# A change to a kernel

A Trainium2 kernel in Tile. Each change is traced through the code before it is run; then its result is given, and at the end why.

## The inputs

From the reference program:

~~~python
D_MODEL = 1024
BATCH = 1
SEQ = 1024
DEPTH = 2
GRID_W = 64
CTX_LEN = 256
MLA_HEADS = 8
MLA_NOPE_DIM = 64
MLA_ROPE_DIM = 32
MLA_V_DIM = 64
MLA_Q_RANK = 256
MLA_KV_RANK = 128
MLA_QK_DIM = MLA_NOPE_DIM + MLA_ROPE_DIM
GDN_HEADS = 4
GDN_HEAD_DIM = 128
GDN_WIDTH = GDN_HEADS * GDN_HEAD_DIM
GDN_CONV = 5
GDN_CHUNK = 64
N_DIR = 2
D_MIX = MLA_HEADS * MLA_V_DIM + GDN_WIDTH
D_FF = 4 * D_MODEL
ROPE_THETA = 10000.0
NORM_EPS = 1e-6
Q_BLOCK = 128
IN_SIZES = (MLA_Q_RANK, MLA_KV_RANK, MLA_ROPE_DIM, 3 * GDN_WIDTH, GDN_WIDTH, N_DIR * GDN_HEADS, N_DIR * GDN_HEADS)
D_IN = MLA_Q_RANK + MLA_KV_RANK + MLA_ROPE_DIM + 4 * GDN_WIDTH + 2 * N_DIR * GDN_HEADS
kernel_name = "hybrid_mla_gdn_prefix_dit"
_drawn_inputs = setup_inputs
def setup_inputs(seed: int = 0) -> dict:
    key = jax.random.key(seed)
    ks = jax.random.split(key, 24)
    f32 = jnp.float32
    L = DEPTH
    def nrm(k, shape, scale):
        return jax.random.normal(k, shape, f32) * scale
    def gain(k, shape):
        return 1.0 + 0.02 * jax.random.normal(k, shape, f32)
    dt = jnp.exp(jax.random.uniform(ks[14], (L, N_DIR, GDN_HEADS), f32, math.log(1e-3), math.log(1e-1)))
    return {
        "x": nrm(ks[0], (BATCH, SEQ, D_MODEL), 1.0),
        "c": nrm(ks[1], (BATCH, D_MODEL), 1.0),
        "ctx": nrm(ks[2], (BATCH, CTX_LEN, D_MODEL), 1.0),
        "c_ctx": nrm(ks[3], (D_MODEL,), 1.0),
        "w_ada": nrm(ks[4], (L, D_MODEL, 6 * D_MODEL), 0.5 * D_MODEL ** -0.5),
        "b_ada": nrm(ks[5], (L, 6 * D_MODEL), 0.01),
        "norm1_g": gain(ks[6], (L, D_MODEL)),
        "w_in": nrm(ks[7], (L, D_MODEL, D_IN), D_MODEL ** -0.5),
        "q_a_g": gain(ks[8], (L, MLA_Q_RANK)),
        "w_q_b": nrm(ks[9], (L, MLA_Q_RANK, MLA_HEADS * MLA_QK_DIM), MLA_Q_RANK ** -0.5),
        "kv_a_g": gain(ks[10], (L, MLA_KV_RANK)),
        "w_kv_b": nrm(ks[11], (L, MLA_KV_RANK, MLA_HEADS * (MLA_NOPE_DIM + MLA_V_DIM)), MLA_KV_RANK ** -0.5),
        "conv_w": nrm(ks[12], (L, GDN_CONV, 3 * GDN_WIDTH), GDN_CONV ** -0.5),
        "a_log": jnp.log(jax.random.uniform(ks[13], (L, N_DIR, GDN_HEADS), f32, 1.0, 16.0)),
        "dt_bias": dt + jnp.log(-jnp.expm1(-dt)),
        "gdn_norm_g": gain(ks[15], (L, GDN_HEAD_DIM)),
        "w_out": nrm(ks[16], (L, D_MIX, D_MODEL), D_MIX ** -0.5),
        "norm2_g": gain(ks[17], (L, D_MODEL)),
        "w_ff1": nrm(ks[18], (L, D_MODEL, D_FF), D_MODEL ** -0.5),
        "w_ff2": nrm(ks[19], (L, D_FF, D_MODEL), D_FF ** -0.5),
        "final_norm_g": gain(ks[20], (D_MODEL,)),
    }
def setup_inputs(seed=0):
    import zlib
    import numpy as np
    out = dict(_drawn_inputs(seed))
    spreads = {}
    factors = {'ctx': 3.812,
     'c_ctx': 2.847,
     'norm1_g': 8.0,
     'q_a_g': 8.0,
     'kv_a_g': 8.0,
     'gdn_norm_g': 8.0,
     'norm2_g': 4.438,
     'final_norm_g': 2.942}
    for name, (base, spread) in spreads.items():
        noise = np.random.default_rng([zlib.crc32(name.encode()), seed]).standard_normal(out[name].shape)
        drawn = base * np.exp(spread * noise) if base else spread * noise
        out[name] = __import__('jax').numpy.asarray(drawn.astype(out[name].dtype))
    for name, factor in factors.items():
        out[name] = (out[name] * factor).astype(out[name].dtype)
    return out
~~~

## The kernel

This version passes the check below. Parts that the changes do not touch are left out, as marked.

~~~python
from contextlib import ExitStack
import numpy as np
import concourse.bass as bass
import concourse.tile as tile
from concourse import mybir
F32 = mybir.dt.float32
F32R = mybir.dt.float32r
BF16 = mybir.dt.bfloat16
AF = mybir.ActivationFunctionType
ALU = mybir.AluOpType
AX = mybir.AxisListType
PSUM = bass.MemoryType.PSUM
DRAM = bass.MemoryType.DRAM
P = 128
D = 1024
NCTX = 256
NLAT = 1024
NT = NCTX + NLAT
NTT = NT // P
# ... lines 20 to 22 left out
H_A = 8
DQK = 96
# ... lines 25 to 27 left out
BLOCKS = [(0, 256), (256, 512), (768, 512)]
# ... lines 29 to 39 left out
SM_SCALE = DQK ** -0.5
# ... lines 41 to 62 left out
def host_layout(inp):
    a = {k: np.asarray(v) for k, v in inp.items()}
    o = {}
    o["xT"] = np.concatenate([a["ctx"][0], a["x"][0]], 0).T.reshape(KD, P, NT).transpose(1, 0, 2)
# ... lines 67 to 81 left out
    wq = a["w_q_b"].reshape(L, 256, H_A, DQK)
    nope = wq[..., :64].reshape(L, 256, 512)
    pe = wq[..., 64:].reshape(L, 256, H_A, 2, 16).transpose(0, 1, 3, 2, 4)
    wq = np.concatenate([nope, pe.reshape(L, 256, 256)], -1)
    o["w_qb"] = wq.reshape(L, 2, P, QB).transpose(0, 2, 1, 3).reshape(L, P, 2 * QB)
    wk = a["w_kv_b"].reshape(L, P, H_A, 128)
# ... lines 88 to 99 left out
class K:
# ... lines 101 to 110 left out
    def run(self):
        nc, io = self.nc, self.io
        with ExitStack() as es:
            self.cst = cst = es.enter_context(self.pool("cst"))
            self.dr = es.enter_context(self.tc.tile_pool(name="dr", bufs=1, space=DRAM))
# ... lines 116 to 141 left out
    def start(self, mmp, pjp, tpp, stp):
        nc, io, cst = self.nc, self.io, self.cst
        with ExitStack() as es:
            sp = es.enter_context(self.pool("start", side=self.osd))
            xt = [sp.tile([P, KD, n], F32, name=f"xt{b}") for b, (_, n) in enumerate(BLOCKS)]
# ... lines 147 to 158 left out
            def xload(b, k):
                t0, n = BLOCKS[b]
                nc.sync.dma_start(xt[b][:, k:k + 4, :], io["xT"][:, k:k + 4, t0:t0 + n])
# ... lines 162 to 165 left out
            for j in range(KD):
# ... lines 167 to 174 left out
                with self.tc.issue_after(ld.ins):
                    for nm, *a in behind[j]:
                        todo[nm](*a)
# ... lines 178 to 191 left out
            nc.scalar.copy(scr, ps[0:16, 0:P])
            nc.sync.dma_start(self.scd.rearrange("v (j p) -> j v p", p=P), scr)
            pa = pjp.tile([P, 16, 2], F32, tag="pj", name="pa")
            with self.hp_():
                for i in range(4):
                    rs = sp.tile([2, 512], F32, tag="rows", name="rows", bufs=2)
                    (nc.vector.tensor_copy if i % 2 else nc.scalar.copy)(rs, rows[i][0:2, :])
                    for j in range(4):
                        nc.tensor.transpose(pa[:, 4 * i + j, :], rs[:, j * P:(j + 1) * P], self.ident[0:2, 0:2])
                nc.vector.tensor_tensor(mod[:, :, :16], pa.rearrange("p m v -> p v m"),
                                        self.bada[0][:, :16].unsqueeze(1).to_broadcast([P, 2, 16]), op=ALU.add)
# ... lines 203 to 217 left out
            for d in range(2):
# ... lines 219 to 223 left out
                self.bigb.append(t.unsqueeze(1).to_broadcast([P, H_G, P]))
            self.w0 = w
    def ada_tile(self, l, m, vs, sp, width, other=()):
        nc = self.nc
        for i in range(D // width):
            s = slice(i * width, (i + 1) * width)
# ... lines 230 to 243 left out
        to = self.mod[l][v][:, m:m + 8]
# ... lines 245 to 257 left out
    def wload(self, src):
        nc = self.nc
        hi = self.wp.tile([P, D], F32R, tag="whi", name="whi", bufs=self.wbufs)
        lo = self.wp.tile([P, D], F32R, tag="wlo", name="wlo", bufs=self.wbufs)
        n = src.shape[-1]
        raw = self.wp.tile([P, D], F32, tag="wraw", name="wraw", bufs=2)
        nc.sync.dma_start(raw[:, :n], src)
        with self.hp_():
            nc.scalar.copy(hi[:, :n], raw[:, :n])
            nc.gpsimd.tensor_tensor(lo[:, :n], raw[:, :n], hi[:, :n].bitcast(F32), op=ALU.subtract)
        return hi, lo
    def mm3(self, ps, lh, ll, rh, rl, start, stop, then=lambda i: None):
        mm = self.nc.tensor.matmul
        then(mm(ps, lhsT=lh, rhs=rh, start=start, stop=False))
        then(mm(ps, lhsT=lh, rhs=rl, start=False, stop=False))
        then(mm(ps, lhsT=ll, rhs=rh, start=False, stop=stop))
    def rstat(self, sq, n, denom, stp, rbp=None):
# ... lines 275 to 277 left out
        for i in range(nt):
            for j, s in enumerate(sq):
# ... lines 280 to 285 left out
        rb = (rbp or stp).tile([P, 512], F32, tag="pj" if rbp else "st", name="rb")
        for i in range(nt):
            nc.tensor.matmul(rb[:, i * P:(i + 1) * P], lhsT=r2[:, i:i + 1].to_broadcast([P, P]), rhs=self.ident,
                             start=True, stop=True)
        return rb
    def norm_mod(self, xs, rb, b, l, which, pool):
# ... lines 292 to 297 left out
        for k in range(KD):
            t = pool.tile([P, 512], F32, tag="nt", name="nt", bufs=3)
            nc.vector.scalar_tensor_tensor(t[:, :n], xs[k], gs[:, k:k + 1], rb[:, :n], op0=ALU.mult, op1=ALU.mult)
            hi = self.hp[b].tile([P, n], F32R, tag=f"hh{b}_{k}", name="hh")
            lo = self.hp[b].tile([P, n], F32R, tag=f"hl{b}_{k}", name="hl")
            if k % 2 == 0:
                nc.scalar.activation(hi, t[:, :n], AF.Identity, bias=sh[:, k:k + 1])
                nc.vector.scalar_tensor_tensor(lo, t[:, :n], sh[:, k:k + 1], hi.bitcast(F32),
                                               op0=ALU.add, op1=ALU.subtract)
            else:
                nc.scalar.activation(t[:, :n], t[:, :n], AF.Identity, bias=sh[:, k:k + 1])
                nc.scalar.copy(hi, t[:, :n])
                nc.gpsimd.tensor_tensor(lo, t[:, :n], hi.bitcast(F32), op=ALU.subtract)
            res.append((hi, lo))
        return res
    def stage1(self, l, last):
        nc, io, dr = self.nc, self.io, self.dr
        es = ExitStack()
        mmp = es.enter_context(self.pool(f"mm1_{l}", space=PSUM, bufs=2))
        pjp = es.enter_context(self.pool(f"pj1_{l}", space=PSUM, bufs=2))
        tpp = es.enter_context(self.pool(f"tp1_{l}", space=PSUM, bufs=3))
        stp = es.enter_context(self.pool(f"st1_{l}", space=PSUM, bufs=1))
        if l == 0:
            self.start(mmp, pjp, tpp, stp)
        self.sv = ExitStack()
        sv = self.sv.enter_context(self.pool(f"sv_{l}", side=self.osd))
        ea = ExitStack()
        sa = ea.enter_context(self.pool(f"s1a_{l}", side=self.osd))
        lat = [1, 2]
        allb = [0, 1, 2]
        qb = lat if last else allb
        def dtile(name, shape):
            return dr.tile(shape, F32, name=f"{name}_{l}")
        self.kTd = dtile("kTd", [NTT, P, H_G, P])
        self.qTd = dtile("qTd", [NTT, P, H_G, P])
# ... lines 333 to 341 stand in the diff
        cw = sa.tile([P, 60], F32, name="cw")
        nc.sync.dma_start(cw, io["conv_w"][l])
        raws = []
        for i in range(2):
            r = sa.tile([P, 1288], F32, name=f"craw{i}")
            nc.gpsimd.memset(r[:, 0:2], 0.0)
            nc.gpsimd.memset(r[:, 258:262], 0.0)
            nc.gpsimd.memset(r[:, 1286:1288], 0.0)
            raws.append(r)
        kvr = {(b, 0): sa.tile([P, BLOCKS[b][1]], F32, name=f"kvr{b}") for b in allb}
        self.ssk = self.small.tile([P, NTT, H_G], F32, tag="ssk", name="ssk")
        self.ssq = self.small.tile([P, NTT, H_G], F32, tag="ssq", name="ssq")
        def weight(m):
            return self.w0.pop(m) if m in self.w0 else self.wload(io["w_in"][l, m])
        def product(w, b, ps=None):
            n = BLOCKS[b][1]
            if ps is None:
                ps = mmp.tile([P, 512], F32, tag="mm", name="mm")
            for k in range(KD):
                s = slice(k * P, (k + 1) * P)
                self.mm3(ps[:, :n], w[0][:, s], w[1][:, s], *self.h[b][k], k == 0, k == KD - 1)
            return ps
        def mtile(m, blocks):
            w = weight(m)
            for b in blocks:
                yield b, BLOCKS[b][1], product(w, b)
        nconv = [0]
        def conv_in(r, b, n, ps):
            o = 2 if b == 0 else BLOCKS[b][0] - 256 + 262
            with self.hp_():
                nc.scalar.copy(r[:, o:o + n], ps[:, :n])
        def conv_tile(m, blocks, it=None):
            r = raws[nconv[0] % 2]
# ... lines 375 to 385 left out
            for c0 in range(o0, 1284, 428):
                c1 = min(c0 + 428, 1284)
                th = sa.tile([P, 428], F32, tag="cth", name="cth", bufs=2)
                nc.scalar.activation(th[:, :c1 - c0], acc[:, c0:c1], AF.Tanh, scale=0.5)
                nc.vector.scalar_tensor_tensor(acc[:, c0:c1], th[:, :c1 - c0], 1.0, acc[:, c0:c1],
# ... lines 391 to 395 left out
        def to_dram_T(dst, o, h, first):
            if first:
                nc.sync.dma_start(dst[0:2, :, h, :].rearrange("t p c -> p t c"),
                                  o[:, 0:256].rearrange("p (t c) -> p t c", c=P))
            nc.sync.dma_start(dst[2:NTT, :, h, :].rearrange("t p c -> p t c"),
                              o[:, 260:1284].rearrange("p (t c) -> p t c", c=P))
        groups = [range(0, 2), range(2, 6), range(6, 10)]
        def transposed(o, h, kind):
            for g in groups:
                if kind == "q" and last and g[0] == 0:
                    continue
                ps = tpp.tile([P, 4, P], F32, tag="tp", name="tp")
                for i, t in enumerate(g):
                    nc.tensor.transpose(ps[:, i, :], tok(o, t), self.ident)
                ng = len(g)
                if kind in "kq":
                    ss = self.ssk if kind == "k" else self.ssq
                    for i, t in enumerate(g):
                        j = sa.tile([P, P], F32, tag="junk", name="junk", bufs=2)
                        nc.scalar.activation(j, ps[:, i, :], AF.Square, accum_out=ss[:, t, h:h + 1])
                if kind in "kv":
                    e = sa.tile([P, 4, P], F32, tag="tev", name="tev", bufs=2)
                    if kind == "k":
                        nc.scalar.copy(e[:, :ng], ps[:, :ng])
                    else:
                        nc.vector.tensor_tensor(
                            e[:, :ng], ps[:, :ng], self.ivk[:, g[0]:g[0] + ng, h:h + 1].to_broadcast([P, ng, P]),
                            op=ALU.mult)
                    d = self.ktd if kind == "k" else self.vtd
                    nc.sync.dma_start(d[g[0]:g[0] + ng, :, h, :].rearrange("t p c -> p t c"), e[:, :ng])
        def keys(h, it=None):
            o = conv_tile(4 + h, allb, it)
            to_dram_T(self.kTd, o, h, True)
# ... lines 429 to 434 stand in the diff
            pss += [tpp.tile([P, 512], F32, tag="tp", name="mm") for _ in range(3)]
            for b in allb:
                n = BLOCKS[b][1]
                ps = pss[0] if b == 0 else pss[2 * b - 1]
                yield b, n, product(w[0], b, ps)
                ps = pss[0][:, 256:] if b == 0 else pss[2 * b]
                product(w[1], b, ps)
                with self.hp_():
                    nc.scalar.copy(kvr[b, 0], ps[:, :n])
        keys(0, first())
        qr = {}
        def low(i):
            for b, n, ps in mtile(14 + i, qb):
                self.low_in(qr, b, i, 14 + i, ps, lr)
        for x in SEQ:
            if x < 4:
                keys(x)
            elif x < 6:
                low(x - 4)
            elif x == 6:
                self.kv_proj(l, kvr, lr, pjp, stp)
            else:
                self.q_proj(l, qr, lr, pjp, stp)
        el.close()
        eb = ExitStack()
        sb = eb.enter_context(self.pool(f"s1b_{l}", side=self.osd))
        ed = ExitStack()
        sd = ed.enter_context(self.pool(f"s1d_{l}", side=self.osd))
        self.kpe(l, mtile(12, allb), sd, tpp)
        self.gates(l, stp)
        for h in range(H_G):
            o = conv_tile(h, qb)
# ... lines 467 to 472 left out
        pr.solve(0, sv)
# ... lines 474 to 476 left out
        pr.solve(1, sv)
        pr.solve(2, sv)
        def gate(h):
            for b, n, ps in mtile(16 + h, qb):
                t0 = BLOCKS[b][0]
                z = sb.tile([P, 512], F32, tag="z", name="z", bufs=2)
                zc = sb.tile([P, 512], F32, tag="zc", name="zc", bufs=1)
                with self.hp_():
                    nc.scalar.copy(zc[:, :n], ps[:, :n])
                nc.scalar.activation(z[:, :n], zc[:, :n], AF.Tanh, scale=0.5)
                nc.vector.scalar_tensor_tensor(z[:, :n], z[:, :n], 1.0, zc[:, :n], op0=ALU.add, op1=ALU.mult)
                nc.sync.dma_start(self.gzd[:, h, t0:t0 + n], z[:, :n])
        for h in range(H_G):
            transposed(conv_tile(8 + h, allb), h, "v")
            if h:
                gate(h - 1)
        gate(H_G - 1)
        self.prepd = pr
        eb.close()
        ea.close()
        es.close()
        self.ws.close()
    def kpe(self, l, it, sp, tpp):
        nc = self.nc
        def c(name, dt=F32):
            tag = {"abT": "G", "kp": "dec", "rope": "pk", "sw": "pq"}[name]
            return sp.tile([P, 512], dt, tag=tag, name=name, bufs=2)
        R1, R2 = slice(64, 80), slice(96, 112)
        tp = tpp.tile([P, 512], F32, tag="tp", name="abp")
        for b, n, ps in it:
            t0 = BLOCKS[b][0]
            ab = c("abT")
            nc.scalar.copy(ab[0:16, :n], ps[0:16, :n])
            for i in range(n // P):
                t = t0 // P + i
                nc.tensor.transpose(tp[:, t * 16:(t + 1) * 16], ab[0:16, i * P:(i + 1) * P], self.ident[:16, :16])
            kp = c("kp")
            if b == 0:
                nc.scalar.copy(kp[64:112, :n], ps[64:112, :n])
            else:
                cos, sin = self.load_rope(lambda: c("rope"), b)
                sw = c("sw")
                for r, q, op in ((R1, R2, ALU.subtract), (R2, R1, ALU.add)):
# ... lines 520 to 528 stand in the diff
        r = []
        t0 = BLOCKS[b][0] - NCTX
        for i in range(2):
            t = new()
            self.nc.sync.dma_start(t, self.io["rope"][:, i, t0:t0 + 512])
            r.append(t)
        return r
    def gates(self, l, stp):
        nc, io, sm = self.nc, self.io, self.small
        sh = [P, 2, NTT, H_G]
        def new(nm):
            return sm.tile(sh, F32, tag=nm, name=nm)
        al = sm.tile([P, 8], F32, tag="al", name="al")
        dt = sm.tile([P, 8], F32, tag="dt", name="dt")
        nc.sync.dma_start(al, io["a_log"][l].partition_broadcast(P))
        nc.sync.dma_start(dt, io["dt_bias"][l].partition_broadcast(P))
        nc.scalar.activation(al, al, AF.Exp)
        nc.vector.tensor_scalar(al, al, -1.0, None, op0=ALU.mult)
        def bc(t, d):
            return t[:, d * 4:d * 4 + 4].unsqueeze(1).to_broadcast([P, NTT, H_G])
        xx, ax, g, be = new("gx"), new("gax"), new("gg"), new("gbe")
        for d in range(2):
            nc.vector.tensor_tensor(xx[:, d], self.ab[:, :, 0, d, :], bc(dt, d), op=ALU.add)
        nc.vector.scalar_tensor_tensor(ax, xx, -1.0, xx, op0=ALU.mult, op1=ALU.max)
        nc.scalar.activation(ax, ax, AF.Exp, scale=-1.0)
        nc.vector.tensor_scalar(ax, ax, 1.0, None, op0=ALU.add)
        nc.scalar.activation(ax, ax, AF.Ln)
        nc.vector.scalar_tensor_tensor(xx, xx, 0.0, ax, op0=ALU.max, op1=ALU.add)
        for d in range(2):
            nc.vector.tensor_tensor(g[:, d], xx[:, d], bc(al, d), op=ALU.mult)
        for d in range(2):
            nc.scalar.activation(be[:, d], self.ab[:, :, 1, d, :], AF.Exp, scale=-1.0)
        nc.vector.tensor_scalar(be, be, 1.0, None, op0=ALU.add)
        nc.vector.reciprocal(be, be)
        ghi = sm.tile(sh, F32R, tag="ghi", name="ghi")
        nc.scalar.copy(ghi, g)
        self.ghi, self.glo = ghi.bitcast(F32), new("glo")
        nc.vector.tensor_tensor(self.glo, g, self.ghi, op=ALU.subtract)
        ps = stp.tile([P, 512], F32, tag="st", name="cum")
        tabs = [self.ctab[:, c:c + P] for c in (C_M0, C_M1, C_ONE)]
        tabs[2:2] = [m.bitcast(F32) for m in self.mlr]
        for i, d in enumerate((0, 1, 0, 1, 0, 1)):
            nc.tensor.matmul(ps[:, i * 40:(i + 1) * 40], lhsT=tabs[min(i, 4)],
                             rhs=g[:, d].rearrange("p t h -> p (t h)"), start=True, stop=True)
        E = sm.tile([P, 3, 2, NTT, H_G], F32, tag="E", name="E")
        nc.scalar.activation(E, ps[:, :240].rearrange("p (a d t h) -> p a d t h", a=3, d=2, t=NTT), AF.Exp)
# ... lines 575 to 577 left out
        se = sm.tile([P, NTT, H_G], F32, tag="se", name="se")
        nc.vector.tensor_scalar(se, self.ssk, 4 * EPS, None, op0=ALU.add)
        self.ivk = sm.tile([P, NTT, H_G], F32, tag="ivk", name="ivk")
# ... lines 581 to 587 left out
    def alpha(self, l, last):
        nc, sm = self.nc, self.small
        t0 = 2 if last else 0
        self.alq = sm.tile([P, NTT, H_G], F32, tag="alq", name="alq")
        self.alq2 = sm.tile([P, NTT, H_G], F32, tag="alq2", name="alq2")
        se = sm.tile([P, NTT, H_G], F32, tag="se2", name="se2")
        s = slice(t0, NTT)
        nc.vector.tensor_scalar(se[:, s], self.ssq[:, s], 4 * EPS, None, op0=ALU.add)
        nc.gpsimd.tensor_tensor(self.alq[:, s], se[:, s],
                                self.mhalf.rearrange("p (t h) -> p t h", h=H_G)[:, s], op=ALU.pow)
        nc.vector.tensor_scalar(self.alq[:, s], self.alq[:, s], GDN_SCALE, None, op0=ALU.mult)
        nc.vector.scalar_tensor_tensor(self.alq2[:, s], self.alq[:, s], 1.0 / P, self.alq[:, s], op0=ALU.mult, op1=ALU.mult)
    def low_in(self, raw, b, i, m, ps, sp):
        n = BLOCKS[b][1]
        raw[b, i] = sp.tile([P, n], F32, name=f"lr{m}_{b}")
        with self.hp_():
            self.nc.scalar.copy(raw[b, i], ps[:, :n])
    def lowrank(self, raw, b, g, sp, stp):
        nc = self.nc
        n = BLOCKS[b][1]
        nm = g.shape[1]
        with self.hp_():
            sq = []
            for i in range(nm):
                s = sp.tile([P, 512], F32, tag="ls", name="ls", bufs=2)
                nc.scalar.activation(s[:, :n], raw[b, i], AF.Square)
                sq.append(s)
            rb = self.rstat(sq, n, P * nm, stp)
            res = []
            for i in range(nm):
                x = raw[b, i]
                nc.vector.scalar_tensor_tensor(x, raw[b, i], g[:, i:i + 1], rb[:, :n], op0=ALU.mult, op1=ALU.mult)
                hi = sp.tile([P, 512], F32R, tag=f"nh{i}", name="nh", bufs=2 - i)
                lo = sp.tile([P, 512], F32R, tag=f"nl{i}", name="nl", bufs=2 - i)
                nc.scalar.copy(hi[:, :n], x)
# ... lines 623 to 633 stand in the diff
        nc.sync.dma_start(g, io["kvg"][l])
        wh, wl = self.wload(io["w_kvb"][l])
        for b, (t0, n) in enumerate(BLOCKS):
            xh, xl = self.lowrank(raw, b, g, sp, stp)[0]
            for m in range(4):
# ... lines 639 to 653 stand in the diff
        nc.sync.dma_start(g, io["qag"][l])
        nc.vector.tensor_scalar(g, g, SM_SCALE, None, op0=ALU.mult)
        wk = [self.wload(io["w_qb"][l, :, k * QB:(k + 1) * QB]) for k in range(2)]
        for b in sorted({b for b, _ in raw}):
            t0, n = BLOCKS[b]
            x = self.lowrank(raw, b, g, sp, stp)
            def qmm(m):
                ps = mmp.tile([P, 512], F32, tag="pj", name="qps")
                s = slice(m * P, (m + 1) * P)
                for k in range(2):
                    self.mm3(ps[:, :n], wk[k][0][:, s], wk[k][1][:, s], x[k][0][:, :n], x[k][1][:, :n], k == 0, k == 1)
# ... lines 665 to 685 stand in the diff
        osd, msd = self.osd, self.msd
        ap0, gp0, ap1, gp1, gp2, ap2 = [es.enter_context(self.pool(f"{n}_{l}", side=sd)) for n, sd in (
            ("at0", msd), ("gd0", osd), ("at1", osd), ("gd1", osd), ("gd2", osd), ("at2", msd))]
        ap, gp = (ap0, ap1, ap2), (gp0, gp1, gp2)
        psA = es.enter_context(self.pool(f"psA_{l}", space=PSUM, bufs=4))
        psG = es.enter_context(self.pool(f"psG_{l}", space=PSUM, bufs=3))
        psO = es.enter_context(self.pool(f"psO_{l}", space=PSUM, bufs=1))
        self.cat = {(k, b): dr.tile([P, BLOCKS[b][1]], F32, name=f"cat{l}_{k}_{b}") for k in range(4) for b in range(3)}
        self.catg = {b: dr.tile([P, H_G, BLOCKS[b][1]], F32, name=f"catg{l}_{b}") for b in range(3)}
        units = self.attention(l, last, ap, psA, psO)
        steps = self.delta(l, last, gp, psG)
        nu, nst = len(units), len(steps)
        marks = []
        done = 0
        for i, s in enumerate(steps):
            j = i * nu // nst - GDN_LAG
            if j > 0 and marks[j - 1]:
                with self.tc.issue_after(marks[j - 1].ins):
                    s()
            else:
                s()
            upto = min(nu, (i + 1) * nu // nst)
            for u in units[done:upto]:
                marks.append(u())
            done = upto
        for u in units[done:]:
            u()
        es.close()
        self.sv.close()
    def attention(self, l, last, ap, psA, psO):
# ... lines 716 to 745 stand in the diff
        nb = [0]
        def front(h, b, half):
            if (h, b) not in cur:
# ... lines 749 to 756 stand in the diff
            mx = self.small.tile([P, 2, nch], F32, tag=f"mx{nch}", name="mx", bufs=3)
# ... lines 758 to 764 stand in the diff
                                        accum_out=mx[:, i, c:c + 1])
            tail = psA.tile([P, 2, 256], F32, tag="a", name="St")
            for i in range(2):
                scores(tail[:, i, :], i, nk - 256, nk)
            for i in range(2):
                keep(i, nch - 1, tail[:, i, :], nk - 256, nk)
            yield
            for i in range(2):
                for c in range(nch - 1):
                    s = psA.tile([P, 512], F32, tag="a", name="S")
                    scores(s, i, c * 512, c * 512 + 512)
                    keep(i, c, s, c * 512, c * 512 + 512)
                    if c < nch - 2:
                        yield
                nc.vector.tensor_reduce(mn[:, i:i + 1], mx[:, i, :], op=ALU.max, axis=AX.X, negate=True)
                nc.scalar.activation(pp[i][:, :nk], pp[i][:, :nk], AF.Exp, bias=mn[:, i:i + 1], accum_out=sm[:, i:i + 1])
                yield
            r = self.small.tile([P, 2], F32, tag="rinv", name="rinv", bufs=3)
            nc.vector.reciprocal(r, sm)
            rd = self.dr.tile([2, P], F32, name=f"rinv{l}_{h}_{b}_{half}")
# ... lines 785 to 791 stand in the diff
            nb[0] += 1
            o = o2[:, nb[0] % 2, :]
            def pv(k0, ph, pl):
                for i, x in enumerate((ph, pl)):
                    for j in range(2):
                        k = k0 + j
                        nc.tensor.matmul(o, lhsT=v[:, k, :], rhs=x[:, j, :], start=k == 0 and i == 0,
                                         stop=k == nkt - 1 and i == 1)
            wait = []
            for k0 in range(0, nkt, 2):
                tp = psA.tile([P, 2, 256], F32, tag="a", name="pt")
                for j in range(2):
                    for i in range(2):
                        self.mark = nc.tensor.transpose(tp[:, j, i * P:(i + 1) * P], pp[i][:, (k0 + j) * P:(k0 + j + 1) * P], self.ident)
                ph = ap.tile([P, 2, 256], F32R, tag="ph", name="ph", bufs=2)
                pl = ap.tile([P, 2, 256], F32R, tag="pl", name="pl", bufs=2)
                nc.scalar.copy(ph, tp)
                nc.vector.tensor_tensor(pl, tp, ph.bitcast(F32), op=ALU.subtract)
                wait.append((k0, ph, pl))
                if len(wait) > PV_LAG:
                    yield
                    pv(*wait.pop(0))
                yield
            for w in wait:
                pv(*w)
                yield
            oh = ap.tile([P, 256], F32, tag="oh", name="oh", bufs=2)
            nc.scalar.copy(oh[0:64], o[64:128])
            ob = ap.tile([P, 256], F32, tag="ob", name="ob", bufs=2)
            nc.vector.tensor_tensor(ob[0:64], o[0:64], oh[0:64], op=ALU.add)
            nc.gpsimd.tensor_tensor(ob[0:64], ob[0:64], rb[0:64], op=ALU.mult)
            nc.sync.dma_start(self.cat[h // 2, b][(h % 2) * 64:(h % 2) * 64 + 64, q0:q0 + 256], ob[0:64])
        keys = [(h, b, half) for h in range(H_A) for b in ([1, 2] if last else [0, 1, 2]) for half in range(1 if b == 0 else 2)]
# ... lines 825 to 837 left out
    def delta(self, l, last, gp, psG):
# ... lines 839 to 861 left out
        def rows(g, w=32):
            return slice(g * w, g * w + w)
        def inverse(s):
# ... lines 865 to 875 left out
            for d in range(2):
                nc.scalar.copy(UD[rows(1 + d), :, rows(d)], block(d, 1 + d, 0))
                for g in range(2 * d, 2 * d + 2):
                    nc.scalar.copy(X64[rows(g), :, rows(g % 2)], block(d, g, 1))
                for g in range(2 - 2 * d, 4 - 2 * d):
                    nc.scalar.copy(U64[rows(g), :, rows(g % 2)], block(d, g, 0))
# ... lines 882 to 887 left out
            for g in range(4):
                nc.scalar.copy(Y32[rows(g ^ 1), :, rows(g // 2)], ps[rows(g // 2), :, rows(g % 2)])
# ... lines 890 to 894 left out
            for d in range(2):
                nc.scalar.copy(X64[rows(1 + d), :, rows(d)], ps[rows(d), :, rows(2 + d)])
                nc.scalar.copy(U64[rows(2 - d), :, rows(1 - d)], ps[rows(1 - d), :, rows(1 - d)])
                for g in (d, d + 2):
                    nc.scalar.copy(U[d][rows(g), :, rows(g ^ 1)], ps[rows(g // 2), :, rows(1 - d)])
# ... lines 900 to 903 left out
            for d in range(2):
                nc.scalar.copy(Y64[rows(1 - d, 64), :, rows(d, 64)], ps[rows(1 - d, 64), :, :64])
# ... lines 906 to 912 left out
        def step(d, s):
            t = ords[d][s]
            want_o = not (last and t < 2)
            def ld(nm, src):
                x = (gb if nm in ("v", "kt") else gp).tile([P, H_G, P], F32, tag=nm, name=nm, bufs=3 if nm == "QK" else 2)
                nc.sync.dma_start(x, src)
# ... lines 919 to 928 left out
            def bc(x):
                return x[:, d, t, :].unsqueeze(2).to_broadcast([P, H_G, P])
# ... lines 931 to 965 left out
            else:
                nc.scalar.copy(Sn, ps)
            if want_o:
# ... lines 969 to 972 left out
                else:
                    oacc[t] = ga.tile([P, H_G, P], F32, tag="oacc", name="oacc", bufs=9)
                    nc.scalar.copy(oacc[t], ps)
# ... lines 976 to 979 left out
        def finish(t):
# ... lines 981 to 995 left out
            nc.gpsimd.tensor_tensor(o, o, rr.unsqueeze(2).to_broadcast([P, H_G, P]), op=ALU.mult)
# ... lines 997 to 1006 left out
        def emit(s):
# ... lines 1008 to 1010 left out
            if s + 1 < NTT:
                its += [inverse(s + 1)]
            together(its)
        return [lambda s=s: emit(s) for s in range(NTT)]
    @staticmethod
    def order(d):
        return list(range(NTT)) if d == 0 else [1, 0] + list(range(NTT - 1, 1, -1))
    def stage3(self, l, last):
# ... lines 1019 to 1030 left out
        for b in blocks:
            for k in korder:
                cat[k, b] = [self.hp[b].tile([P, BLOCKS[b][1]], F32R, tag=f"{nm}{b}_{k}", name="cat") for nm in ("hh", "hl")]
        for k in korder:
            for b in blocks:
                n = BLOCKS[b][1]
                hi, lo = cat[k, b]
                raw = cp.tile([P, 512], F32, tag="craw", name="craw", bufs=3)[:, :n]
                nc.sync.dma_start(raw, self.cat[k, b] if k < 4 else self.catg[b][:, k - 4, :])
                nc.scalar.copy(hi, raw)
                (nc.vector if k % 2 else nc.gpsimd).tensor_tensor(lo, raw, hi.bitcast(F32), op=ALU.subtract)
        ec.close()
        sp = es.enter_context(self.pool(f"s3_{l}", side=self.msd))
# ... lines 1044 to 1051 left out
        xw = NLAT if last else NT
        xk = {k: sp.tile([P, xw], F32, name=f"x{k}") for k in (range(KD) if self.msd == "left" else reversed(range(KD)))}
        x = {(k, b): xk[k][:, BLOCKS[b][0] - NT + xw:BLOCKS[b][0] - NT + xw + BLOCKS[b][1]] for b in blocks for k in range(KD)}
        acc = {b: NormAcc(self, BLOCKS[b][1], tp, nc.vector) for b in blocks}
        def out_tile(m, w, b):
            n = BLOCKS[b][1]
            ps = mmp.tile([P, 512], F32, tag="mm", name="ops")
            for j, k in enumerate(korder):
                s = slice(k * P, (k + 1) * P)
                self.mm3(ps[:, :n], w[0][:, s], w[1][:, s], *cat[k, b], j == 0, j == KD - 1)
            g1 = self.mod[l][1 if b == 0 else 0][:, 16 + m:17 + m]
            nc.vector.scalar_tensor_tensor(x[m, b], ps[:, :n], g1, x[m, b], op0=ALU.mult, op1=ALU.add)
            acc[b].eng = nc.gpsimd if m < KD - 2 else nc.vector
# ... lines 1065 to 1079 left out
        def norm2(b):
            rb = self.rstat([acc[b].t], BLOCKS[b][1], D, stp)
            self.h[b] = self.norm_mod([x[k, b] for k in range(KD)], rb, b, l, 1, tp)
        for i, b in enumerate(blocks):
            for j, m in enumerate(ms):
# ... lines 1085 to 1100 left out
        pieces = [(1, slice(0, 512)), (2, slice(0, 256)), (2, slice(256, 512))]
        if not last:
            self.xd = {}
            pieces = [(b, slice(0, BLOCKS[b][1])) for b in blocks]
        pending, acc = [], {}
        fg = self.vec[:, L * 64:]
        def end_norm(b, c):
            t0, n = BLOCKS[b][0] + c.start - NCTX, c.stop - c.start
            rb = self.rstat([acc[b, c.start].t], n, D, stp)
            if not last:
                self.h[b] = self.norm_mod([x[k, b] for k in range(KD)], rb, b, l + 1, 0, tp)
# ... lines 1112 to 1114 left out
            if np_:
                rs = tp.tile([P, 512], F32, tag="rsb", name="rsb", bufs=2)
                nc.scalar.copy(rs[:, :n], rb[:, :n])
            for k in range(KD):
                xs = x[k, b][:, c]
                if k < KD - np_:
                    nc.vector.scalar_tensor_tensor(xs, xs, fg[:, k:k + 1], rb[:, :n], op0=ALU.mult, op1=ALU.mult)
# ... lines 1122 to 1124 left out
                nc.sync.dma_start(self.out[k, :, t0:t0 + n], xs)
                yield
        def ff1(w, b, cols=None):
            hi = mp.tile([P, BLOCKS[b][1]], F32R, tag=f"ah{b}", name="ah", bufs=2)
            lo = mp.tile([P, BLOCKS[b][1]], F32R, tag=f"al{b}", name="al", bufs=2)
            for c in cols or [slice(0, BLOCKS[b][1])]:
                n = c.stop - c.start
                ps = mmp.tile([P, 512], F32, tag="mm", name="fps")
                for k in range(KD):
                    s = slice(k * P, (k + 1) * P)
                    self.mm3(ps[:, :n], w[0][:, s], w[1][:, s], *(t[:, c] for t in self.h[b][k]), k == 0, k == KD - 1)
                r = mp.tile([P, 512], F32, tag="relu", name="relu", bufs=2)
                nc.scalar.activation(r[:, :n], ps[:, :n], AF.Relu)
                nc.scalar.activation(hi[:, c], r[:, :n], AF.Square)
                nc.gpsimd.tensor_tensor(r[:, :n], r[:, :n], r[:, :n], op=ALU.mult)
                nc.vector.tensor_tensor(lo[:, c], r[:, :n], hi[:, c].bitcast(F32), op=ALU.subtract)
                yield hi, lo
        def ff2(w, act, b, c, m):
            n = c.stop - c.start
            s = slice(m * P, (m + 1) * P)
            ps = mmp.tile([P, 512], F32, tag="mm", name="f2ps")
            for i, a in enumerate(act):
                self.mm3(ps[:, :n], w[i][0][:, s], w[i][1][:, s], *(t[:, c] for t in a), i == 0, i == FB - 1)
# ... lines 1148 to 1151 left out
        for fi in range(nf):
# ... lines 1153 to 1170 left out
            for b, c in pieces if end else [(b, slice(0, BLOCKS[b][1])) for b in blocks]:
                if late and b == late[0]:
                    for act[late] in ff1(w1[late[1]], b, [slice(0, 256), slice(256, 512)]):
# ... lines 1174 to 1199 left out
class NormAcc:
    def __init__(self, kk, n, pool, eng, bufs=2, sq=2):
        self.bufs, self.sq = bufs, sq
        self.kk, self.n, self.pool, self.eng = kk, n, pool, eng
        self.t = None
    def add(self, x):
        nc, n = self.kk.nc, self.n
# ... lines 1207 to 1209 left out
        else:
            s = self.pool.tile([P, 512], F32, tag="nsq", name="nsq", bufs=self.sq)
            nc.scalar.activation(s[:, :n], x, AF.Square)
            self.eng.tensor_tensor(self.t[:, :n], self.t[:, :n], s[:, :n], op=ALU.add)
class Prep:
    STEPS = [range(0, 4), range(4, 8), range(8, 10)]
    def __init__(self, kk, l, last, sp, tpp, pjp):
        self.kk, self.nc, self.l, self.last, self.sp, self.tpp = kk, kk.nc, l, last, sp, tpp
        self.pjp = pjp
        self.QKd, self.blocks = {}, {}
        self.Ad = {(d, i): kk.dr.tile([len(r), H_G * HS], F32, name=f"A{l}_{d}_{i}")
                   for d in range(2) for i, r in enumerate(self.STEPS)}
    def c(self, name):
        return self.sp.tile([P, H_G, P], F32, tag=name, name=name, bufs=1 if name == "KQ" else 2)
    def decay(self, t):
        kk, nc, dr = self.kk, self.nc, self.kk.dr
        kT = self.c("pk")
        nc.sync.dma_start(kT, kk.kTd[t])
        ps = self.tpp.tile([P, H_G, P], F32, tag="tp", name="gps")
# ... lines 1229 to 1231 left out
        nc.scalar.copy(G, ps)
        KQ = None
        if not (self.last and t < 2):
            qT = self.c("pq")
            nc.sync.dma_start(qT, kk.qTd[t])
# ... lines 1237 to 1240 left out
            nc.scalar.copy(KQ, ps)
        for d in range(2):
            gm = []
            c = (C_M0, C_M1)[d]
            for nm, g in (("gm", kk.ghi), ("gl", kk.glo)):
                t_ = self.sp.tile([P, H_G, P], F32R, tag=nm, name=nm)
                nc.gpsimd.tensor_tensor(
                    t_, kk.ctab[:, c:c + P].unsqueeze(1).to_broadcast([P, H_G, P]),
                    g[:, d, t, :].unsqueeze(2).to_broadcast([P, H_G, P]), op=ALU.mult)
                gm.append(t_)
            ps = self.pjp.tile([P, H_G, P], F32, tag="pj", name="dps")
            for i in range(2):
                nc.tensor.matmul(ps, lhsT=kk.mlr[d], rhs=gm[i], start=i == 0, stop=False)
            nc.tensor.matmul(ps, lhsT=kk.identb, rhs=kk.bigb[d], start=False, stop=True)
# ... lines 1255 to 1257 left out
            for h in range(H_G):
                nc.vector.scalar_tensor_tensor(A[:, h, :], G[:, h, :], kk.nw[:, d, t, h:h + 1], dec[:, h, :],
                                               op0=ALU.mult, op1=ALU.mult)
            nc.sync.dma_start(self.a_view(d, kk.order(d).index(t)), A)
# ... lines 1262 to 1269 left out
    def solve(self, bi, sp):
        nc, dr = self.nc, self.kk.dr
# ... lines 1272 to 1274 left out
        both = sp.tile([P, 32, 2, 32], F32, tag="both", name="both")
        X, raw = both.rearrange("p i k j -> k p i j")
        lb = sp.tile([P, 32, 32], F32, tag="blb", name="blb")
        for d in range(2):
            a = self.Ad[d, bi][:, :]
            nc.sync.dma_start((raw if d else lb)[d * hp:d * hp + hp],
                              bass.AP(a.tensor, a.offset, [[32 * P + 32, hp], [P, 32], [1, 32]]))
        nc.scalar.copy(lb[hp:npart], raw[hp:npart].rearrange("p i j -> p j i"))
        nc.gpsimd.memset(X[:npart], 0.0)
        nc.gpsimd.memset(both.rearrange("p i k j -> p (i k j)")[:npart, 0:2048:65], 1.0)
        tmp = sp.tile([P, 272], F32, tag="btmp", name="btmp")
        eng = nc.gpsimd
        for j in range(31):
            c, n = j + 1, 31 - j
            tv = tmp[:npart, :c * n].rearrange("p (c i) -> p c i", c=c)
            eng.tensor_tensor(tv, X[:npart, 0:c, j:j + 1].to_broadcast([npart, c, n]),
                              lb[:npart, j:j + 1, j + 1:32].to_broadcast([npart, c, n]), op=ALU.mult)
            xv = X[:npart, 0:c, j + 1:32]
            eng.tensor_tensor(xv, xv, tv, op=ALU.add)
        nc.scalar.copy(raw[:npart], X[:npart].rearrange("p c i -> p i c"))
        n = len(steps)
        Bd = dr.tile([n * H_G, 2, P, 64], F32, name=f"B{self.l}_{bi}")
        for d in range(2):
            for g in range(4):
                nc.sync.dma_start(Bd[:, (g + d) % 2, 32 * g:32 * g + 32],
                                  both[d * hp + g:d * hp + hp:4].rearrange("p i k j -> p i (k j)"))
        for si, s in enumerate(steps):
            self.blocks[s] = Bd[si * H_G:si * H_G + H_G].rearrange("h q p k -> p (h q) k")
def kernel(**inputs):
# ... lines 1304 to 1307 left out
    io = {n: nc.dram_tensor(n, a.shape, mybir.dt.from_np(a.dtype), kind="ExternalInput").ap() for n, a in arrays.items()}
# ... lines 1309 to 1314 left out
~~~

## The check

Each version is built for the chip and then run in the instruction-level simulator with its race detector on. The run must end, and the outputs must be finite and agree with the reference within bounds. A version can fail by a data race, a semaphore race, a deadlock, NaN or inf, wrong values, a read of memory that it has not written, or a refusal by the build. The simulator fills memory that was never written with NaN and refuses most reads of bytes that still belong to an earlier tile. Tile gives a tile its slot at its first write; tiles of one tag take their slots in the order in which the code first writes them, while other ready work may be reordered; a deadlock over slots is found when the kernel is built. The race detector takes semaphore waits and drains, with what follows from them, as order. Queue order serves between TensorE's matmuls and transposes, except in the row-tile case below; on another engine it does not order a compute instruction's write after an earlier compute instruction's read, whatever the distance. It also counts as data races, when nothing orders them, two engines on one PSUM bank and 32-partition quadrant, reads included; two matmuls from different row tiles of one tiling mode into one bank and quadrant; and two Pool instructions in which different Q7 cores both read or both write the same 16 partitions, the cores being counted from each operand's start partition. A wait on an engine's compute instruction covers its earlier compute instructions. Most reads of SBUF or PSUM bytes last written under another tensor's name are refused, padding included.

## Change 1, to the kernel above

~~~diff
--- before.py
+++ after.py
@@ -333,9 +333,9 @@
         self.ktd = dtile("ktd", [NTT, P, H_G, P])
         self.vtd = dtile("vtd", [NTT, P, H_G, P])
         self.gzd = dtile("gzd", [P, H_G, NT])
-        self.kd = dtile("kd", [H_A, DQK, NT])
-        self.qd = dtile("qd", [H_A, DQK, NT])
-        self.vd = dtile("vd", [H_A, P, NTT, 64])
+        self.kd = dtile("kd", [H_A, 2, DQK, NT])
+        self.qd = dtile("qd", [H_A, 2, DQK, NT])
+        self.vd = dtile("vd", [H_A, P, NTT, P])
         self.gng = self.small.tile([P, 1], F32, tag="gng", name="gng")
         nc.sync.dma_start(self.gng, io["gng"][l])
         nc.vector.tensor_scalar(self.gng, self.gng, 0.5, None, op0=ALU.mult)
@@ -429,6 +429,7 @@
             transposed(o, h, "k")
         el = ExitStack()
         lr = el.enter_context(self.pool(f"lr_{l}", side=self.osd))
+        self.open_stage(sv, lr)
         def first():
             w = [weight(m) for m in (4, 13)]
             pss = [mmp.tile([P, 512], F32, tag="mm", name="mm") for _ in range(2)]
@@ -520,9 +521,13 @@
                     nc.vector.tensor_tensor(sw[r, :n], ps[q, :n], sin[q], op=ALU.mult)
                     nc.vector.tensor_tensor(kp[r, :n], ps[r, :n], cos[r], op=ALU.mult)
                     nc.vector.tensor_tensor(kp[r, :n], kp[r, :n], sw[r, :n], op=op)
+            parts = [sp.tile([P, 512], F32R, tag=nm, name=nm) for nm in ("gm", "gl")]
             for r, o in ((R1, 64), (R2, 80)):
-                nc.sync.dma_start(self.kd[:, o:o + 16, t0:t0 + n].rearrange("h r n -> r h n"),
-                                  kp[r, :n].unsqueeze(1).to_broadcast([16, H_A, n]))
+                nc.scalar.copy(parts[0][r, :n], kp[r, :n])
+                nc.gpsimd.tensor_tensor(parts[1][r, :n], kp[r, :n], parts[0][r, :n].bitcast(F32), op=ALU.subtract)
+                for i, x in enumerate(parts):
+                    nc.sync.dma_start(self.kd[:, i, o:o + 16, t0:t0 + n].rearrange("h r n -> r h n"),
+                                      x[r, :n].bitcast(F32).unsqueeze(1).to_broadcast([16, H_A, n]))
         self.ab = self.small.tile([P, NTT, 2, 2, H_G], F32, tag="ab", name="ab")
         nc.scalar.copy(self.ab, tp[:, :160].rearrange("p (t a d h) -> p t a d h", t=NTT, a=2, d=2))
     def load_rope(self, new, b):
@@ -623,11 +628,20 @@
                 nc.vector.tensor_tensor(lo[:, :n], x, hi[:, :n].bitcast(F32), op=ALU.subtract)
                 res.append((hi, lo))
         return res
-    def staged(self, sp, src, n):
-        t = sp.tile([P, 512], F32, tag="stg", name="stg", bufs=3)
+    def open_stage(self, sv, sp):
+        both = sv.tile([P, 2048], F32R, tag="both", name="stg")
+        blb = sv.tile([P, 1024], F32R, tag="blb", name="stg")
+        own = sp.tile([P, 1024], F32R, name="stg")
+        self.stg = [both[:, :1024], both[:, 1024:], blb, own]
+        self.nstg = 0
+    def staged(self, src, view):
+        t = self.stg[self.nstg % 4]
+        self.nstg += 1
+        hi, lo = view(t)
         with self.hp_():
-            self.nc.scalar.copy(t[:, :n], src)
-        return t
+            self.nc.scalar.copy(hi, src)
+            self.nc.vector.tensor_tensor(lo, src, hi.bitcast(F32), op=ALU.subtract)
+        return t.bitcast(F32)
     def kv_proj(self, l, raw, sp, mmp, stp):
         nc, io = self.nc, self.io
         g = sp.tile([P, 1], F32, name="kvg")
@@ -639,15 +653,18 @@
                 ps = mmp.tile([P, 512], F32, tag="pj", name="kps")
                 s = slice(m * P, (m + 1) * P)
                 self.mm3(ps[:, :n], wh[:, s], wl[:, s], xh[:, :n], xl[:, :n], True, True)
-                t = self.staged(sp, ps[:, :n], n)
-                nc.sync.dma_start(self.kd[2 * m:2 * m + 2, 0:64, t0:t0 + n], t[:, :n])
+                t = self.staged(ps[:, :n], lambda t: (t[:, :n], t[:, 512:512 + n]))
+                for i in range(2):
+                    nc.sync.dma_start(self.kd[2 * m:2 * m + 2, i, 0:64, t0:t0 + n], t[:, i * 512:i * 512 + n])
             for o in range(0, n, P):
                 t = (t0 + o) // P
                 ps = mmp.tile([P, 512], F32, tag="pj", name="vps")
                 self.mm3(ps, xh[:, o:o + P], xl[:, o:o + P], wh[:, 512:], wl[:, 512:], True, True)
-                e = self.staged(sp, ps, 512)
-                nc.sync.dma_start(self.vd[:, :, t, :].rearrange("h p c -> p h c"),
-                                  e.rearrange("p (h c) -> p h c", c=64))
+                def heads(t):
+                    e = t.rearrange("p (h c) -> p h c", c=P)
+                    return e[:, :, 0:64], e[:, :, 64:]
+                e = self.staged(ps.rearrange("p (h c) -> p h c", c=64), heads)
+                nc.sync.dma_start(self.vd[:, :, t, :].rearrange("h p c -> p h c"), e.rearrange("p (h c) -> p h c", c=P))
     def q_proj(self, l, raw, sp, mmp, stp):
         nc, io = self.nc, self.io
         g = sp.tile([P, 2], F32, name="qag")
@@ -665,21 +682,24 @@
                 return ps
             for m in range(4):
                 ps = qmm(m)
-                t = self.staged(sp, ps[:, :n], n)
-                nc.sync.dma_start(self.qd[2 * m:2 * m + 2, 0:64, t0:t0 + n], t[:, :n])
+                t = self.staged(ps[:, :n], lambda t: (t[:, :n], t[:, 512:512 + n]))
+                for i in range(2):
+                    nc.sync.dma_start(self.qd[2 * m:2 * m + 2, i, 0:64, t0:t0 + n], t[:, i * 512:i * 512 + n])
             if b:
                 rope = self.load_rope(lambda: sp.tile([P, 512], F32, tag="rope", name="rope", bufs=2), b)
             ps = [qmm(4), qmm(5)]
             for m in range(2):
                 if b:
-                    t = sp.tile([P, 512], F32, tag="stg", name="rq1", bufs=3)
+                    t = sp.tile([P, 512], F32, tag="rq1", name="rq1", bufs=1)
                     q2 = sp.tile([P, 512], F32, tag="ls", name="rq2", bufs=2)
                     nc.vector.tensor_tensor(t, ps[m], rope[0], op=ALU.mult)
                     nc.vector.tensor_tensor(q2, ps[1 - m], rope[1], op=ALU.mult)
                     nc.gpsimd.tensor_tensor(t, t, q2, op=ALU.add if m else ALU.subtract)
                 else:
-                    t = self.staged(sp, ps[m][:, :n], n)
-                nc.sync.dma_start(self.qd[:, 64 + 16 * m:80 + 16 * m, t0:t0 + n], t[:, :n])
+                    t = ps[m][:, :n]
+                x = self.staged(t[:, :n], lambda t: (t[:, :n], t[:, 512:512 + n]))
+                for i in range(2):
+                    nc.sync.dma_start(self.qd[:, i, 64 + 16 * m:80 + 16 * m, t0:t0 + n], x[:, i * 512:i * 512 + n])
     def stage2(self, l, last):
         dr = self.dr
         es = ExitStack()
@@ -716,30 +736,16 @@
         nc = self.nc
         ap, ap1, ap2 = ap
         cur = {}
-        def parts(hi, lo, src):
-            p, m = src.shape[0], src.shape[1]
-            w = 1 if len(src.shape) == 2 else src.shape[2]
-            for c in range(0, m, 512 // w):
-                e = min(m, c + 512 // w)
-                raw = ap1.tile([P, 512], F32, tag="raw", name="raw", bufs=3)[:p, :(e - c) * w]
-                if w > 1:
-                    raw = raw.rearrange("p (t n) -> p t n", n=w)
-                nc.sync.dma_start(raw, src[:, c:e])
-                nc.scalar.copy(hi[:, c:e], raw)
-                eng = nc.gpsimd if len(cur) > 3 else nc.vector
-                eng.tensor_tensor(lo[:, c:e], raw, hi[:, c:e].bitcast(F32), op=ALU.subtract)
         def load(h):
-            t = {}
-            for nm in ("kh", "kl"):
-                t[nm] = (ap2 if h % 2 else ap1).tile([DQK, NT], F32R, tag=nm, name=nm)
-            parts(t["kh"], t["kl"], self.kd[h])
-            t["v"] = v = ap2.tile([P, NTT, P], F32R, tag="v", name="v", bufs=2)
-            parts(v[:, :, 0:64], v[:, :, 64:], self.vd[h])
-            cur[h] = t
+            k = (ap2 if h % 2 else ap1).tile([DQK, 2, NT], F32R, tag="k", name="k")
+            nc.sync.dma_start(k.bitcast(F32), self.kd[h].rearrange("s r n -> r s n"))
+            v = ap2.tile([P, NTT, P], F32R, tag="v", name="v", bufs=2)
+            nc.sync.dma_start(v.bitcast(F32), self.vd[h])
+            cur[h] = k, v
         def loadq(h, b):
             t0, n = BLOCKS[b]
-            cur[h, b] = r = [ap1.tile([DQK, 512], F32R, tag=nm, name=nm, bufs=2) for nm in ("qh", "ql")]
-            parts(r[0][:, :n], r[1][:, :n], self.qd[h, :, t0:t0 + n])
+            cur[h, b] = q = ap1.tile([DQK, 2, 512], F32R, tag="q", name="q", bufs=3)
+            nc.sync.dma_start(q[:, :, :n].bitcast(F32), self.qd[h, :, :, t0:t0 + n].rearrange("s r n -> r s n"))
         state = {}
         self.mark = None
         o2 = psO.tile([P, 2, 256], F32, name="o2")
@@ -749,8 +755,8 @@
                 loadq(h, b)
             if h not in cur:
                 load(h)
-            t = cur[h]
-            qh, ql = cur[h, b]
+            kk, v = cur[h]
+            qq = cur[h, b]
             nk = NCTX if b == 0 else NT
             nch = (nk + 511) // 512
             sm = self.small.tile([P, 2], F32, tag="sm", name="sm", bufs=3)
@@ -758,7 +764,7 @@
             mn = self.small.tile([P, 2], F32, tag="mn", name="mn", bufs=3)
             def scores(s, i, c0, c1):
                 q = slice(half * 256 + i * P, half * 256 + (i + 1) * P)
-                self.mm3(s, qh[:, q], ql[:, q], t["kh"][:, c0:c1], t["kl"][:, c0:c1], True, True)
+                self.mm3(s, qq[:, 0, q], qq[:, 1, q], kk[:, 0, c0:c1], kk[:, 1, c0:c1], True, True)
             pp = [ap.tile([P, NT], F32, tag="p", name="p", bufs=4) for _ in range(2)]
             def keep(i, c, s, c0, c1):
                 nc.vector.tensor_scalar(pp[i][:, c0:c1], s, 1.0, None, op0=ALU.mult, op1=ALU.max,
@@ -785,7 +791,7 @@
             nc.sync.dma_start(rd.rearrange("i p -> p i"), r)
             rb = ap2.tile([P, 256], F32, tag="rb", name="rb", bufs=1)
             nc.sync.dma_start(rb[0:64], rd.rearrange("i p -> (i p)").partition_broadcast(64))
-            state[h, b, half] = (pp, rb, nk // P, t["v"])
+            state[h, b, half] = (pp, rb, nk // P, v)
         def back(h, b, half):
             pp, rb, nkt, v = state.pop((h, b, half))
             q0 = half * 256
~~~

### Trace

1. The hunks in order.
- `kd`, `qd` grow to [8, 2, 96, 1280], `vd` to [8, 128, 10, 128], all F32 in DRAM.
- `open_stage(sv, lr)` is called before `first()`.
- `kpe` splits `kp` into two F32R tiles with tags "gm", "gl" in `sd`, with a ScalarE copy, a GpSimd subtract and two DMAs per range.
- `open_stage` makes F32R tiles `both` [128, 2048] and `blb` [128, 1024] in `sv`, and `own` in `lr`. `staged` rotates over four views and writes hi on ScalarE, lo on VectorE.
- `kv_proj`: two DMAs per k tile; v is staged as hi|lo per head.
- `q_proj`: the same; new tag "rq1", bufs=1.
- `attention`: `parts` is removed; `k`, `v`, `q` are F32R tiles filled by `nc.sync.dma_start(k.bitcast(F32), ...)`.
- `scores` and `state` read the new tiles.

2. Tag sizes in `sv`. `solve` makes "both" as [P, 32, 2, 32] F32, 2048 × 4 = 8192 bytes, and "blb" as [P, 32, 32], 4096 bytes. The new tiles are 8192 and 4096 bytes, so neither tag grows. `own` adds 4096 bytes and "rq1" 2048 to `lr`, while "stg" (3 × 2048) leaves it. The total in `lr` is equal.

3. Slot order in `sv`. Can the staging tile and the `solve` tile wait on each other? The staging views are last touched in `q_proj` or `kv_proj`, inside the `SEQ` loop. `pr.solve(0, sv)` comes after `el.close()`, `kpe` and `gates`. The staging tile is written first in code order and its release needs only its own DMAs, none of which reads anything from `solve`. No cycle forms. `solve` writes `raw`, `X` and `lb` in its own new tiles before reading them.

4. Rotation in `kv_proj`. Block 0 (n = 256): m = 0..3 take views 0..3, writing columns 0:256 and 512:768. The DMAs read `t[:, i*512:i*512+n]`, which are 0:256 and 512:768. Two v tiles take views 0 and 1, and `heads` writes 8 × (0:64, 64:128), all 1024 columns, before the DMA reads 1024. Blocks 1 and 2 make 8 calls each, 22 in all, with n = 512 filling both halves. Views 0 and 1 share one tile at disjoint columns; Tile tracks reads and writes, so a rewrite of a view follows the DMA that read it. No unwritten column is read.

5. PSUM readers in `staged`. ScalarE and VectorE both read `src`, one bank. The Trainium skill, page "PSUM — Partial Sum Buffer", states that two engines on one bank and quadrant collide even when both read. The VectorE line has `hi.bitcast(F32)` as second input, so it waits on the ScalarE copy, and only one of its inputs is in PSUM. For `q_proj` with b = 0, `ps[0]` and `ps[1]` hold both "pj" slots and each is released after its two reads.

6. The lambdas. `lambda t: (t[:, :n], t[:, 512:512 + n])` binds its own `t` and is called at once inside `staged`, so `n` is the current block's. In the rope branch `staged(t[:, :n], ...)` reads "rq1", written whole for n = 512. With bufs=1, m = 1 takes the slot after the two reads of m = 0, which need nothing from m = 1.

7. DRAM shapes. `kd[2m:2m+2, i, 0:64, t0:t0+n]` is 2 × 64 rows of n against 128 partitions of n; only the head stride doubles. `qd[:, i, 64+16m:80+16m]` is 8 × 16 rows. For `kd`, rows 0:64 come from `kv_proj` and rows 64:96 from `kpe`, both i, all three blocks, so `load` reads written bytes. For the last layer `qd` block 0 is unwritten and `keys` lists only blocks 1 and 2.

8. `kpe` partitions. R1 is 64:80 and R2 is 96:112. Both inputs and the output of the GpSimd subtract start at the same partition, 64 or 96. Counted from each operand's start, each 16-partition instruction uses one core. The two subtracts of a block touch partitions 64:80 and 96:112, disjoint. In the next block the same core count lands on the same partitions. For b = 0, `kp[64:112]` is written whole. The DMAs read only rows `r` of `parts`. "gm" in `Prep.decay` is [P, 4, 128] F32R, 2048 bytes, the same size; the line passing the pool to `Prep` is left out. Each block's `parts` are released after four DMAs.

9. Waits lost with `parts`. The matmuls in `scores` waited on the ScalarE and VectorE or GpSimd writes; they now wait on the DMA that writes the same tile. Tag "k" has one slot per pool and alternates by `h % 2`, as "kh" did. Size: 2 × 1280 × 4 = 10240 bytes, equal to kh plus kl. "q" is 3 × 4096 = 12288 against 8192 for qh/ql plus 6144 for "raw", so `at1` shrinks by 2048.

10. Operand legality of the new loads. `k`, `v` and `q` are F32R tiles read as F32R matmul operands: `kk[:, 0, c0:c1]`, `qq[:, 0, q]`, `lhsT=v[:, k, :]`. Their only writer is a SyncE DMA through an F32 view. The Trainium skill, page "DMA: Bandwidth & Descriptors", states that a float32r destination always counts as a cast and that casts need the GpSimd queue. With `.bitcast(F32)` both sides are F32, so the DMA alone is a plain copy and allowed. The remaining question is the consumer. In the printed lines before the change, F32R matmul operands such as `whi`/`wlo`, `hh`/`hl`, `nh`/`nl`, `ph`/`pl`, `ah`/`al`, `cat` and `gm` are each produced by an engine instruction with an F32R output, and `bitcast(F32)` appears only on reads. The removed `parts` spent a raw tile, a copy and a subtract to keep that form. The change introduces the first F32R operand whose producer writes it as F32. Whether the build checks that such an operand was rounded by its producer, the Trainium skill does not say. No printed line closes this.

11. Values, if the build accepts. hi and lo are rounded on the F32R write in stage 1, carried as raw bytes through DRAM, and come back bit for bit. `mm3` receives qh, ql, kh, kl in the old order. `v` holds hi in columns 0:64 and lo in 64:128, matching `o[0:64]` plus `o[64:128]`. The bitcast views are of the same tiles and DRAM tensors, so names agree between writer and reader.

12. Weighing. Steps 2 to 9 and 11 close: no race, no slot cycle, no unwritten read, the same arithmetic. The one open point is step 10, `nc.sync.dma_start(k.bitcast(F32), ...)` feeding an F32R matmul. No printed line or rule shows a refusal, the DMA itself is legal by its matching dtypes, and the bytes are already rounded. A refusal at build would come first if such a check exists. The forecast is a pass, with that load as the riskiest access, closed for the DMA by the `.bitcast(F32)` and for the values by the F32R writes in `staged`.

Verdict before the run: it passes the check (chance of passing: 57 in 100).

### Result

The version passed the check. It also gave the right result on a Trainium2 chip.

## Why change 1 passed

A near version read memory that it had not written, or went out of bounds:

~~~text
RuntimeError: Attempt to read data for sbuf tensor kp_1999 (id: 320) accessed memory that's potentially conflicting with
  - nh_1285 (line 626, 
~~~

From that version to this one:

~~~diff
--- before.py
+++ after.py
@@ -523,8 +523,7 @@
                     nc.vector.tensor_tensor(kp[r, :n], kp[r, :n], sw[r, :n], op=op)
             parts = [sp.tile([P, 512], F32R, tag=nm, name=nm) for nm in ("gm", "gl")]
-            a = slice(64, 112)
-            nc.scalar.copy(parts[0][a, :n], kp[a, :n])
-            nc.gpsimd.tensor_tensor(parts[1][a, :n], kp[a, :n], parts[0][a, :n].bitcast(F32), op=ALU.subtract)
             for r, o in ((R1, 64), (R2, 80)):
+                nc.scalar.copy(parts[0][r, :n], kp[r, :n])
+                nc.gpsimd.tensor_tensor(parts[1][r, :n], kp[r, :n], parts[0][r, :n].bitcast(F32), op=ALU.subtract)
                 for i, x in enumerate(parts):
                     nc.sync.dma_start(self.kd[:, i, o:o + 16, t0:t0 + n].rearrange("h r n -> r h n"),
~~~

The closest risk was the new hi/lo split in `kpe`, which reads `kp`. That tile is written in two ways. For b = 0, `nc.scalar.copy(kp[64:112, :n], ps[64:112, :n])` fills all 48 partitions. For blocks 1 and 2 the rope loop writes only `kp[r, :n]` with r in R1 = 64:80 and R2 = 96:112, so partitions 80:96, 16 of them, stay unwritten.

The near version read `kp[a, :n]` with `a = slice(64, 112)`, which covers that gap. The message names `kp_1999` as the tensor read and `nh_1285` as a conflicting owner. `nh` lives in `lr`, closed by `el.close()` before `sd` opens on the same side, so the gap likely still held its bytes. The message does not give the block; likely it is block 1, the first with the gap. The deciding rule is the check's: most reads of SBUF or PSUM bytes last written under another tensor's name are refused.

This version moves the copy and the subtract inside `for r, o in ((R1, 64), (R2, 80))`, so each read matches a written range. The kernel before the change was protected the same way, since its DMA read `kp[r, :n]`.

In the near version the DMAs took only rows `r`, so the stale partitions likely never reached `kd`; no chip run of that version is shown.

The trace in hindsight. Step 8 held the deciding lines: R1, R2 and the reads confined to `r`. It stated the write of `kp` only for b = 0 and did not note that blocks 1 and 2 leave 80:96 unwritten.

Step 12 ranked the `k.bitcast(F32)` load as the riskiest access. The result settles that doubt of step 10 for this load only: the build accepted it, and the chip run gave the right values.

Step 8 rested on a left-out line for the pool given to `Prep`. Step 4's numbering of the views took `kv_proj` to come before `q_proj`; the order of `SEQ` is not printed, and its conclusion does not depend on it.

To carry over. When a change adds an engine read of a tile that some branch writes only in separate partition ranges, compare the read's range with the writes of every branch. One span across the ranges includes the unwritten gap between them.
